# A change to a kernel

A Trainium2 kernel in raw Bass for eight cores. Each change is traced through the code before it is run; then its result is given, and at the end why.

## The inputs

From the reference program:

~~~python
D_MODEL = 1024
BATCH = 8
SEQ = 8192
DEPTH = 1
DEC_BATCH = 16
DEC_SEQ = 32
CHUNK = 64
D_MIX = D_MODEL
D_POOL = D_MIX // 2
D_HG = D_MIX - D_POOL
POOL_WINDOWS = (2, 4, 8, 16)
N_POOL_GROUPS = len(POOL_WINDOWS)
POOL_GROUP = D_POOL // N_POOL_GROUPS
POOL_HIST = max(POOL_WINDOWS) - 1
HG_HEAD_DIM = 128
HG_HEADS = D_HG // HG_HEAD_DIM
D_IN = D_POOL + 4 * D_HG
D_FF = -(-8 * D_MODEL // (3 * 256)) * 256
EPS = 1e-6
def setup_inputs(seed: int = 0) -> dict:
    key = jax.random.key(seed)
    ks = jax.random.split(key, 20)
    f32 = jnp.float32
    def nrm(k, shape, scale):
        return jax.random.normal(k, shape, f32) * scale
    return {
        "x_prompt": nrm(ks[0], (BATCH, SEQ, D_MODEL), 1.0),
        "x_sample": nrm(ks[1], (DEC_BATCH, DEC_SEQ, D_MODEL), 1.0),
        "cache_pool": nrm(ks[2], (DEPTH, DEC_BATCH, POOL_HIST, D_POOL), 1.0),
        "state_hgrn": nrm(ks[3], (DEPTH, DEC_BATCH, HG_HEADS, HG_HEAD_DIM, HG_HEAD_DIM), 0.5),
        "g_pre_mix": 1.0 + nrm(ks[4], (DEPTH, D_MODEL), 0.05),
        "w_in": nrm(ks[5], (DEPTH, D_MODEL, D_IN), D_MODEL ** -0.5),
        "w_pool": nrm(ks[6], (DEPTH, N_POOL_GROUPS, POOL_GROUP, POOL_GROUP), POOL_GROUP ** -0.5),
        "pool_scale": 1.0 + nrm(ks[7], (DEPTH, D_POOL), 0.05),
        "lb_logits": nrm(ks[8], (DEPTH + 1, D_HG), 0.5),
        "g_hg_norm": 1.0 + nrm(ks[9], (DEPTH, HG_HEAD_DIM), 0.05),
        "w_out": nrm(ks[10], (DEPTH, D_MIX, D_MODEL), D_MIX ** -0.5),
        "g_post_mix": 1.0 + nrm(ks[11], (DEPTH, D_MODEL), 0.05),
        "g_pre_ffn": 1.0 + nrm(ks[12], (DEPTH, D_MODEL), 0.05),
        "w_gate": nrm(ks[13], (DEPTH, D_MODEL, D_FF), D_MODEL ** -0.5),
        "w_up": nrm(ks[14], (DEPTH, D_MODEL, D_FF), D_MODEL ** -0.5),
        "w_down": nrm(ks[15], (DEPTH, D_FF, D_MODEL), D_FF ** -0.5),
        "g_post_ffn": 1.0 + nrm(ks[16], (DEPTH, D_MODEL), 0.05),
    }
~~~

## The kernel

This version passes the check below. Parts that the changes do not touch are left out, as marked.

~~~python
from contextlib import ExitStack
import numpy as np
import concourse.bass as bass
import concourse.mybir as mybir
from concourse.bass_utils import run_bass_kernel_spmd
F32 = mybir.dt.float32
BF16 = mybir.dt.bfloat16
AF = mybir.ActivationFunctionType
ALU = mybir.AluOpType
D = 1024
DIN = 2560
DFF = 2816
NFC = DFF // 128
SEQ = 8192
TT = 512
NT_FULL = SEQ // TT
CH = 32
EPS = 1e-6
NSLOT = 4
# ... lines 20 to 22 left out
RD = float(D) ** 0.5
RH = float(128) ** 0.5
# ... lines 25 to 29 left out
    maskneg = np.where((s // CH == t // CH) & (s <= t), -1.0, 0.0).astype(np.float32)
    band = np.zeros((128, 4, 128), np.float32)
    band0 = np.zeros((128, 4, 128), np.float32)
    bandp = np.zeros((128, 4, 16), np.float32)
# ... lines 34 to 39 left out
    bands_s = np.zeros((64, 2, 4, 64), np.float32)
# ... lines 41 to 50 left out
def ns(t):
    return 1 if t == 0 else 4
def pt(t):
    return 64 if t == 0 else 128
def tk(t):
# ... lines 56 to 61 stand in the diff
def w_units(t, b):
    if b in ("q", "f"):
        return [("W", t, b, i) for i in range(4)]
# ... lines 65 to 78 stand in the diff
    cast = [("N1C", t, j) for j in range(ns(t))]
    tr = [("N1T", t, j) for j in range(ns(t))]
# ... lines 81 to 85 left out
    return out
# ... lines 87 to 93 stand in the diff
        side.setdefault(int(first + k * step), []).extend(it)
def merge(main, side):
    out = []
    for k, it in enumerate(main):
        out.append(it)
        out += side.get(k, [])
    for k in sorted(side):
        if k >= len(main):
# ... lines 102 to 174 stand in the diff
    for fc in range(NFC):
# ... lines 176 to 179 left out
    side = {}
    t1, t2 = p + 1, p + 2
# ... lines 182 to 194 left out
    if t2 <= NT:
        side.setdefault(2, []).append(("XL", t2))
# ... lines 197 to 205 stand in the diff
    t1, t2 = p + 1, p + 2
    main = []
    side = {}
# ... lines 209 to 216 stand in the diff
            side.setdefault(2 * j + 5, []).append(("N2S", t1, j))
            side.setdefault(2 * j + 7, []).append(("N2C", t1, j))
# ... lines 219 to 221 left out
    for k, (nh, b) in enumerate(((0, 0), (0, 1), (0, 2), (1, 0), (1, 1), (1, 2))):
# ... lines 223 to 230 left out
        for j in range(4):
# ... lines 232 to 236 left out
            if b == 2 and nh == 1:
# ... lines 238 to 244 stand in the diff
    return merge(main, side)
# ... lines 246 to 250 left out
    if it[0] in ("G", "U"):
# ... lines 252 to 255 left out
def place_blocks(items):
    num, keys, begin, end = {}, [], [], []
    for i, it in enumerate(items):
# ... lines 259 to 267 left out
    ins = {}
    for n, (key, rep) in enumerate(keys):
        free = end[n - NSLOT] + 1 if n >= NSLOT else 0
        assert free <= begin[n], (n, key, free, begin[n])
        if 2 <= n < NSLOT:
# ... lines 273 to 280 stand in the diff
    out = []
    for i, it in enumerate(items):
# ... lines 283 to 297 left out
    def wait_ge(self, sem, val):
        if val > self.top.get(sem.name, 0):
            self.top[sem.name] = val
            self.h.wait_ge(sem, val)
def build_program(NT=NT_FULL):
# ... lines 303 to 310 left out
    def sb(name, shape, dt):
        return stack.enter_context(nc.sbuf_tensor(name, list(shape), dt))
# ... lines 313 to 318 left out
    gpre_d = din("g_pre_mix", [D])
    win_d = din("w_in", [D, DIN])
    wpool_d = din("w_pool", [4, 128, 128])
    pscale_d = din("pool_scale", [512])
    lbl_d = din("lb_logits", [2, 512])
    ghg_d = din("g_hg_norm", [128])
    wout_d = din("w_out", [D, D])
    gpm_d = din("g_post_mix", [D])
    gffn_d = din("g_pre_ffn", [D])
# ... lines 328 to 331 left out
    cid_d = din("c_ident", [128, 128])
    cmk_d = din("c_maskneg", [128, 128])
    cbd_d = din("c_band", [128, 512])
    cb0_d = din("c_band0", [128, 512])
    cbp_d = din("c_bandp", [128, 64])
    cbs_d = din("c_bands_s", [64, 512])
# ... lines 338 to 347 left out
    xb = [sb(f"xb{i}", [128, 4, D], F32) for i in range(3)]
# ... lines 349 to 351 left out
    actF_p = sb("actF", [128, 8, TT], BF16)
# ... lines 353 to 355 left out
    sgg_p = sb("sgg", [128, 4, 512], BF16)
    ufp = sb("ufp", [128, 512], F32)
# ... lines 358 to 364 stand in the diff
    dec_p = sb("dec", [128, 4, 16], F32)
    dec_s = sb("dec_s", [128, 4, 2], F32)
    attm = sb("attm", [128, 4, 128], BF16)
    yhg = sb("yhg", [128, 512], BF16)
    yT_p = sb("yT", [128, 8, TT], BF16)
    hT_p = sb("hT", [128, NFC, TT], BF16)
# ... lines 371 to 380 stand in the diff
    band = sb("band", [128, 4, 128], BF16)
    bandp = sb("bandp", [128, 4, 16], BF16)
# ... lines 383 to 386 left out
    gpre, gffn, pscale = cst[:, 0:8], cst[:, 8:16], cst[:, 16:20]
    lbt = cst[:, 20:28].rearrange("p (a h) -> p a h", a=2)
# ... lines 389 to 395 stand in the diff
    u_s, hist, v_s, sgg_s = hT_p[0:64, 7, :], hT_p[0:64, 8, :], hT_p[0:64, 9, :], hT_p[0:64, 10, :]
    qf_s = late(11, 1)[:, 0:256].rearrange("p (h n) -> p h n", h=4)
    nkT_s = late(11, 1)[:, 256:512].rearrange("p (h n) -> p h n", h=4)
    band0 = late(12, 1).rearrange("p (g d) -> p g d", g=4)
    bands_s = late(13, 1)[0:64, :].rearrange("p (a g n) -> p a g n", a=2, g=4)
# ... lines 401 to 406 stand in the diff
    for it in items:
        k = it[0] + it[2] if it[0] == "W" else it[0]
        count[k] = count.get(k, 0) + 1
# ... lines 410 to 416 stand in the diff
        bank_prev[key] = on_bank.get(b)
        on_bank[b] = key
    for it in items:
        k = it[0]
        if k == "W":
            put(rotation["W"] % 3 if it[1] < 2 else (4, 7)[rotation["W"] % 2], it)
            rotation["W"] += 1
        elif k in ("G", "U"):
# ... lines 425 to 442 stand in the diff
            put(0, it)
        elif k == "WF":
# ... lines 445 to 450 left out
    for it in items:
        if it[0] in ("N1C", "N2C"):
# ... lines 453 to 456 left out
        if it[0] in ("N1S", "N2S", "FQ", "OS", "DQ"):
            jk_prev[it] = on_jk
            on_jk = it
    gate_no = {}
    for it in items:
# ... lines 462 to 467 stand in the diff
            ends[num[block_of(it)]] = it
# ... lines 469 to 471 left out
    for it in items:
# ... lines 473 to 481 left out
    names = ["const_dve", "const_act", "const_pool", "wpt_full", "wpt_evac",
# ... lines 483 to 495 stand in the diff
    ld_ring = [sem(f"ld_ring{i}") for i in range(NSLOT)]
# ... lines 497 to 514 left out
    def v_of(t, j):
        return v_s if t == 0 else v_bf[:, j, :]
    def sgg_of(t, j):
        return sgg_s if t == 0 else sgg_p[:, j, :]
    def qf_of(t):
        return qf_s if t == 0 else qf_p[:, :, :]
# ... lines 521 to 524 left out
    def S_of(t, c):
        return S_s[c] if t == 0 else S32[:, :, :]
# ... lines 527 to 533 stand in the diff
        return bank(key).bitcast(BF16)
# ... lines 535 to 573 left out
    def scratch(key):
# ... lines 575 to 578 left out
        if key[0] == "wgu":
# ... lines 580 to 585 stand in the diff
        return 24 + 4 * (no("OS", t, j) % 2)
    def block_no(it):
        return num[block_of(it)]
    def tensor_program(h):
        q = Mono(h)
        def take(key):
            if bank_prev[key] is not None:
                s_, v_ = evac_of(bank_prev[key])
                q.wait_ge(s_, v_)
        def weights(it):
# ... lines 596 to 601 left out
            if key[0] == "wout":
                q.wait_ge(S["fold_evac"], 4 * no("WF", key[1]))
            return ring[n % NSLOT]
        q.wait_ge(S["const_dve"], 1)
# ... lines 606 to 620 stand in the diff
                P = pt(t)
                a = "n1" if k == "N1T" else "n2"
# ... lines 623 to 647 left out
            elif k == "E":
                t, j = it[1], it[2]
# ... lines 650 to 655 stand in the diff
                    for g in range(4):
# ... lines 657 to 681 left out
            elif k == "A":
                t, j = it[1], it[2]
# ... lines 684 to 690 stand in the diff
                    ins = h.matmul(bv[0:P, hd, 0:P], nkT_of(t)[:, hd, cols], qf_of(t)[:, hd, cols],
# ... lines 692 to 707 stand in the diff
                P = pt(t)
                q.wait_ge(S["a_evac"], no("A", t, j))
                q.wait_ge(S["wv_evac"], no("W", t, "v", j))
                take(it)
                bv = bank(it).rearrange("p (h v) -> p h v", h=4)
                for hd in range(4):
                    ins = h.matmul(bv[0:P, hd, :], attm[0:P, hd, 0:P], v_of(t, j)[0:P, hd * 128:(hd + 1) * 128],
# ... lines 715 to 732 stand in the diff
                P = pt(t)
                q.wait_ge(S["oy_done"], no("OY", t, j))
# ... lines 735 to 749 left out
                ins.then_inc(S["f_full"], 1)
# ... lines 751 to 757 stand in the diff
                for kc in range(8):
# ... lines 759 to 775 left out
    def scalar_program(h):
# ... lines 777 to 781 left out
        def free_xn(it):
            prev = xn_prev[it]
# ... lines 784 to 794 stand in the diff
                                       scale=pscale[:, g:g + 1])
# ... lines 796 to 818 left out
            elif k == "W":
                t, b, i = it[1], it[2], it[3]
                P, T = pt(t), tk(t)
                q.wait_ge(S[f"w{b}_full"], no(*it))
                if b == "q":
# ... lines 824 to 832 stand in the diff
                    if t == 0 or (t == NT and i == 3):
                        if t > 0:
                            q.wait_ge(S["st_misc"], 64)
                        h.activation(ufp[0:P, :], bank(it)[0:P, :], AF.Copy).then_inc(S["ufp_done"], 1)
                    h.activation(u_of(t, i)[0:P, :], bank(it)[0:P, :], AF.Copy).then_inc(S["wu_evac"], 1)
# ... lines 838 to 855 left out
            elif k == "SB":
                c = it[2]
                q.wait_ge(S["ld_sh"], 32)
                h.activation(Sbf[c][:, :, :], S_s[c], AF.Copy).then_inc(S["sb_bf"], 1)
            elif k == "S" and it[1] > 0:
# ... lines 861 to 876 stand in the diff
                    ins = h.activation(junk[0:P, hd * 128:(hd + 1) * 128], bv[0:P, hd, :], AF.Square,
# ... lines 878 to 916 left out
            elif k == "DQ":
# ... lines 918 to 923 left out
                h.activation(junk[0:P, 0:512], bank(key)[0:P, :], AF.Square, accum_out=stat_of(t)[0:P, col:col + 1]).then_inc(
# ... lines 925 to 949 stand in the diff
            elif k in ("N1T", "N2T"):
# ... lines 951 to 956 left out
                h.tensor_tensor(dst[:, :, j * 128:j * 128 + P],
                                bank16(it).rearrange("p (c t) -> p c t", t=128)[:, :, 0:P],
                                g8.unsqueeze(2).to_broadcast([128, 8, P]), ALU.mult).then_inc(S[a + "_evac"], 1)
# ... lines 960 to 968 stand in the diff
                h.tensor_scalar(f[:, 0:T], f[:, 0:T], lc1[:, hd:hd + 1], lc0[:, hd:hd + 1], ALU.mult, ALU.add).then_inc(
                    S["ga_f"], 1)
                q.wait_ge(S["ga_f"], gn + 1)
                if gn > 0:
# ... lines 973 to 991 stand in the diff
            elif k == "A":
# ... lines 993 to 1006 stand in the diff
                elif chunk(t, j, c) > 0:
                    q.wait_ge(S["s_mul"], no(*it) - 1)
                    q.wait_ge(S["s_bf"], chunk(t, j, c))
                cg = 4 * j + c
                h.tensor_tensor(Sx, Sx, bank(("P", t, j, c)).rearrange("p (h v) -> p h v", h=4), ALU.subtract).then_inc(
# ... lines 1012 to 1058 left out
            elif k == "DQ":
# ... lines 1060 to 1063 left out
                if nh == 0:
# ... lines 1065 to 1067 left out
                    else:
                        q.wait_ge(S["f_x"], no("FR", min(t + 1, NT), 3))
                        if t >= 2:
                            q.wait_ge(S["d_x"], no("DX", t - 1, j))
                        dst = fb[:, j, :]
                    h.tensor_tensor(dst[0:P, :], bank(key)[0:P, :], gpf_bc[0:P, 0:512], ALU.mult).then_inc(
                        S["d_evac"], 1)
# ... lines 1075 to 1080 stand in the diff
                        S["d_evac"], 1)
# ... lines 1082 to 1091 left out
    def gpsimd_program(h):
# ... lines 1093 to 1098 left out
        h.memset(hist32, 0.0).then_inc(S["hist_zero"], 1)
        h.memset(mhalf, -0.5)
# ... lines 1101 to 1111 stand in the diff
                sv = ring[s][:]
# ... lines 1113 to 1128 left out
                elif key[0] == "wdn":
                    nh, b = key[1]
                    nf = nfc_of(b)
                    h.dma_start(out=sv[:, 0:nf * 512].rearrange("p (k n) -> p k n", k=nf),
                                in_=wd_d[b * 1024:b * 1024 + nf * 128, nh * 512:(nh + 1) * 512].rearrange(
# ... lines 1134 to 1142 stand in the diff
            elif k == "N1R":
                t = it[1]
                q.wait_ge(S["n1_sq"], no("N1S", t, ns(t) - 1))
# ... lines 1146 to 1154 left out
            elif k == "OS":
# ... lines 1156 to 1169 stand in the diff
                q.wait_ge(S["d_ss"], no(*it))
                h.tensor_tensor(stat_of(t)[0:P, 60 + j:61 + j], stat_of(t)[0:P, 56 + j:57 + j], mhalf[0:P, 0:1], ALU.pow).then_inc(
                    S["d_rstd"], 1)
                q.wait_ge(S["d_x"], no(*it))
                if t == 0:
                    h.dma_start(out=ys_d, in_=xs_sb[:, :]).then_inc(S["st_ys"], 16)
                else:
                    r0 = (t - 1) * TT + j * 128
                    h.dma_start(out=y_d[r0:r0 + 128, :], in_=x_of(t, j)).then_inc(st_y[t % 3][j], 16)
# ... lines 1179 to 1184 stand in the diff
            h.dma_start(out=dst, in_=src, allow_slow_non_contiguous=True).then_inc(S["ld_const"], 16)
        q.wait_ge(S["hist_zero"], 1)
        for c in range(2):
            h.dma_start(out=hist32[32 * c + 17:32 * c + 32, :], in_=cpool_d[c]).then_inc(S["ld_cpool"], 16)
# ... lines 1189 to 1191 left out
        for it in items:
# ... lines 1193 to 1213 left out
            elif k == "XL":
# ... lines 1215 to 1222 stand in the diff
            elif k == "SO":
                c = it[2]
                q.wait_ge(S["s_mul"], no("S", 0, 0, c))
                h.dma_start(out=nhs_d[c].rearrange("h k v -> k h v"), in_=S_s[c]).then_inc(S["st_misc"], 16)
# ... lines 1227 to 1237 left out
        q.wait_ge(S["st_misc"], 96)
        q.wait_ge(S["st_ys"], 16)
        for t in range(max(NT - 2, 1), NT + 1):
            for j in range(4):
# ... lines 1242 to 1253 stand in the diff
        def _(h):
# ... lines 1255 to 1276 left out
    consts = make_consts()
# ... lines 1278 to 1303 left out
~~~

## The check

Each version is built for the chip and then run in the instruction-level simulator with its race detector on. The run must end, and the outputs must be finite and agree with the reference within bounds. A version can fail by a data race, a semaphore race, a deadlock, NaN or inf, wrong values, a read of memory that it has not written, or a refusal by the build. The simulator fills memory that was never written with NaN and refuses most reads of bytes that still belong to an earlier tile.

## Change 1, to the kernel above

~~~diff
--- before.py
+++ after.py
@@ -56,6 +56,8 @@
     return 64 if t == 0 else TT
 def ncj(t):
     return pt(t) // CH
+def pair_of(t, k):
+    return range(2 * k, 2 * k + 2)
 def nfc_of(b):
     return 8 if b < 2 else 6
 WB = {"u": 0, "q": 1, "f": 2, "v": 3, "g": 4}
@@ -65,14 +67,10 @@
     return [("W", t, b, j) for j in range(ns(t))]
 def sub_pieces(t, j):
     if t == 0:
-        return [[("A", 0, 0), ("P", 0, 0, 0), ("P", 0, 0, 1)], [("S", 0, 0, 0), ("S", 0, 0, 1), ("O", 0, 0)],
-                [("Q", 0, 0, 0), ("Q", 0, 0, 1), ("OS", 0, 0)]]
-    out = [[("A", t, j), ("P", t, j, 0)], [("P", t, j, 1), ("S", t, j, 0)], [("O", t, j), ("Q", t, j, 0)],
-           [("P", t, j, 2), ("S", t, j, 1)], [("Q", t, j, 1)], [("P", t, j, 3), ("S", t, j, 2)],
-           [("Q", t, j, 2)], [("S", t, j, 3)], [("Q", t, j, 3), ("OS", t, j)]]
-    if t == 1 and j == 0:
-        out[2] = [("O", t, j)]
-    return out
+        return [[("A", 0, 0), ("P", 0, 0, 0)], [("S", 0, 0, 0), ("S", 0, 0, 1), ("O", 0, 0)],
+                [("Q", 0, 0), ("OS", 0, 0)]]
+    return [[("A", t, j), ("P", t, j, 0)], [("S", t, j, 0)], [], [("S", t, j, 1), ("P", t, j, 1)], [],
+            [("S", t, j, 2), ("O", t, j)], [], [("Q", t, j), ("S", t, j, 3)], [("OS", t, j)]]
 def norm1(t):
     out = [[("N1S", t, j)] for j in range(ns(t))]
     out += [[("N1R", t)]]
@@ -87,7 +85,7 @@
 def gates(t):
     out = []
     for h in range(4):
-        out += [[("GA", t, h)], [("GB", t, h)]]
+        out += [[("GA", t, h), ("GM", t, h)], [("GB", t, h)]]
     return out
 def spread(side, items, first, step):
     for k, it in enumerate(items):
@@ -102,73 +100,88 @@
             out += side[k]
     return out
 def mix2(t):
-    out = []
-    for j in range(ns(t)):
-        out.append([("E", t, j)])
-    for j in range(ns(t)):
-        out.append([("NK", t, j)])
+    out = [[("NK", t, 0)]]
     for j in range(ns(t)):
         pieces = sub_pieces(t, j)
         if j > 0:
             pieces[2] = pieces[2] + [("OY", t, j - 1)]
             pieces[4] = pieces[4] + [("TL", t, j - 1)]
+        if j + 1 < ns(t):
+            pieces[6] = pieces[6] + [("NK", t, j + 1)]
+        pieces[7] = pieces[7] + [("E", t, j)]
         out += pieces
+    out += [[], [], [("OY", t, ns(t) - 1)], [], [("TL", t, ns(t) - 1)]]
     return out
 def plan_start():
-    out = [("WPT",), ("N1S", 0, 0), ("N1R", 0), ("N1C", 0, 0), ("N1T", 0, 0)]
+    out = [("N1S", 0, 0), ("N1R", 0), ("N1C", 0, 0), ("N1T", 0, 0)]
     for grp in norm1(1):
         out += grp
-    out += w_units(0, "q") + w_units(1, "q")
+    out += [("LB",), ("WPT",)]
     for i in range(4):
         out += [("W", 0, "f", i), ("GA", 0, i), ("GB", 0, i)]
     for i in range(4):
         out += [("W", 1, "f", i), ("GA", 1, i), ("GB", 1, i)]
+    for t in (0, 1):
+        for i in range(4):
+            out += [("W", t, "q", i), ("GM", t, i)]
     out += w_units(0, "v") + w_units(1, "v")
-    out += [("NK", 0, 0), ("SB", 0, 0), ("SB", 0, 1)]
-    subs0 = sub_pieces(0, 0)
+    out += [("SB", 0, 0), ("SB", 0, 1), ("NK", 0, 0)]
+    sub_s = sub_pieces(0, 0)
     subs = [sub_pieces(1, j) for j in range(4)]
     wg = w_units(0, "g") + w_units(1, "g")
     wu = w_units(0, "u") + w_units(1, "u")
-    for grp in subs0:
-        out += grp
-    out += [("SO", 0, 0), ("SO", 0, 1)]
-    out += [("NK", 1, j) for j in range(4)]
+    out += sub_s[0] + [("NK", 1, 0)] + sub_s[1]
     for k, grp in enumerate(subs[0]):
         out += grp
+        if k == 0:
+            out += sub_s[2]
+        if k == 3:
+            out += [("SO", 0, 0), ("SO", 0, 1), ("OY", 0, 0)]
+        if k == 4:
+            out += [("TL", 0, 0)]
         if k < 5:
             out.append(wg[k])
-    out += [("OY", 0, 0), ("TL", 0, 0)]
+        if k == 6:
+            out.append(("NK", 1, 1))
     for k, grp in enumerate(subs[1]):
         out += grp
-        if k == 1:
+        if k == 2:
             out.append(("OY", 1, 0))
-        if k == 3:
+        if k == 4:
             out.append(("TL", 1, 0))
         if k < 5:
             out.append(wu[k])
-    out += [("UO", 0), ("E", 0, 0)]
+        if k == 6:
+            out.append(("NK", 1, 2))
+    out += [("UO", 0), ("HI",), ("E", 0, 0)]
     for k, grp in enumerate(subs[2]):
         out += grp
-        if k == 1:
+        if k == 2:
             out.append(("OY", 1, 1))
-        if k == 3:
+        if k == 4:
             out.append(("TL", 1, 1))
-        if k < 4:
-            out.append(("E", 1, k))
+        if k == 6:
+            out.append(("NK", 1, 3))
+        if k == 8:
+            out.append(("WF", 0))
+        if k in (1, 3, 5, 7):
+            out.append(("E", 1, k // 2))
     out += [("GAIN",)]
     for k, grp in enumerate(subs[3]):
         out += grp
-        if k == 1:
+        if k == 2:
             out.append(("OY", 1, 2))
-        if k == 3:
+        if k == 4:
             out.append(("TL", 1, 2))
+        if k == 6:
+            out.append(("WF", 1))
     out += [("F", 0, 0, 0), ("F", 0, 0, 1), ("FQ", 0, 0), ("OY", 1, 3), ("FR", 0, 0)]
-    out += [("F", 1, 0, 0), ("F", 1, 0, 1), ("FQ", 1, 0), ("N2S", 0, 0), ("TL", 1, 3)]
-    out += [("F", 1, 1, 0), ("F", 1, 1, 1), ("FQ", 1, 1), ("N2C", 0, 0), ("FR", 1, 0)]
-    out += [("F", 1, 2, 0), ("F", 1, 2, 1), ("FQ", 1, 2), ("N2T", 0, 0), ("N2S", 1, 0), ("FR", 1, 1)]
-    out += [("F", 1, 3, 0), ("F", 1, 3, 1), ("FQ", 1, 3), ("N2S", 1, 1), ("N2C", 1, 0), ("FR", 1, 2), ("N2T", 1, 0),
-            ("N2C", 1, 1), ("N2S", 1, 2), ("FR", 1, 3), ("N2T", 1, 1), ("N2C", 1, 2), ("N2S", 1, 3), ("N2T", 1, 2),
-            ("N2C", 1, 3), ("N2T", 1, 3)]
+    out += [("F", 1, 1, 0), ("F", 1, 1, 1), ("FQ", 1, 1), ("N2S", 0, 0), ("TL", 1, 3)]
+    out += [("F", 1, 0, 0), ("F", 1, 0, 1), ("FQ", 1, 0), ("N2C", 0, 0), ("FR", 1, 1)]
+    out += [("F", 1, 3, 0), ("F", 1, 3, 1), ("FQ", 1, 3), ("N2T", 0, 0), ("N2S", 1, 1), ("FR", 1, 0)]
+    out += [("F", 1, 2, 0), ("F", 1, 2, 1), ("FQ", 1, 2), ("N2S", 1, 0), ("N2C", 1, 1), ("FR", 1, 3), ("N2T", 1, 1),
+            ("N2C", 1, 0), ("N2S", 1, 3), ("FR", 1, 2), ("N2T", 1, 0), ("N2C", 1, 3), ("N2S", 1, 2), ("N2T", 1, 3),
+            ("N2C", 1, 2), ("N2T", 1, 2)]
     return out
 def plan_a(p, NT):
     main = []
@@ -197,9 +210,9 @@
         for j in range(4):
             side.setdefault((18 + 2 * j) * per, []).append(("N1S", t2, j))
         side.setdefault(25 * per, []).append(("N1R", t2))
-        for k, hs in enumerate((28, 29, 34, 38)):
+        for k, hs in enumerate((26, 28, 33, 36)):
             side.setdefault(hs * per, []).append(("N1C", t2, k))
-        for k, hs in enumerate((32, 37, 40, 42)):
+        for k, hs in enumerate((30, 34, 37, 43)):
             side.setdefault(hs * per, []).append(("N1T", t2, k))
     return merge(main, side)
 def plan_b(p, NT):
@@ -209,8 +222,6 @@
     if t1 <= NT:
         for j in range(4):
             main += [("F", t1, j, 0), ("F", t1, j, 1)]
-        side.setdefault(0, []).append(("OY", t1, 3))
-        side.setdefault(4, []).append(("TL", t1, 3))
         for j in range(4):
             side.setdefault(2 * j + 1, []).append(("FQ", t1, j))
             side.setdefault(2 * j + 3, []).append(("FR", t1, j))
@@ -238,7 +249,7 @@
                 side.setdefault(len(main) - 1, []).append(("DX", p, j))
             if wb == "f":
                 at = len(main) - 1 + 2 * j
-                side.setdefault(at, []).append(("GA", t2, j))
+                side.setdefault(at, []).extend([("GA", t2, j), ("GM", t2, j)])
                 side.setdefault(at + 2, []).append(("GB", t2, j))
     if withw and t2 == NT:
         side.setdefault(len(main), []).append(("UO", t2))
@@ -273,8 +284,6 @@
             free = items.index(("N1R", 1)) + 1
         if rep == 1:
             ins.setdefault(free, []).append(("LC", n))
-            if key[0] == "wout":
-                ins.setdefault(free, []).append(("WF", key[1]))
             ins.setdefault(begin[n], []).append(("ST", n))
         else:
             ins.setdefault(free, []).append(("LR", n))
@@ -358,7 +367,6 @@
     th = [sb(f"th{i}", [128, TT], F32) for i in range(3)]
     tR = sb("tR", [128, TT], F32)
     tE1 = sb("tE1", [128, TT], F32)
-    tE2 = sb("tE2", [128, TT], F32)
     qf_p = sb("qf", [128, 4, TT], BF16)
     nkT_p = sb("nkT", [128, 4, TT], BF16)
     nk = sb("nk", [128, 4, 512], BF16)
@@ -371,10 +379,11 @@
     hT_s = sb("hT_s", [128, NFC, 64], BF16)
     sgate = [sb(f"sgate{i}", [128, TT], BF16) for i in range(2)]
     S32 = sb("S32", [128, 4, 128], F32)
-    Sbf = [sb(f"Sbf{i}", [128, 4, 128], BF16) for i in range(2)]
+    Sbf = [sb(f"Sbf{i}", [128, 4, 128], BF16) for i in range(4)]
     ring = [sb(f"ring{i}", [128, 4096], BF16) for i in range(NSLOT)]
     fb = sb("fb", [128, 4, 512], F32)
     fb1 = sb("fb1", [128, 512], F32)
+    tE2 = fb1
     junk = sb("junk", [128, D], BF16)
     ident = sb("ident", [128, 128], BF16)
     maskneg = sb("maskneg", [128, 128], F32)
@@ -389,7 +398,7 @@
     lbv, lc0, lc1, ghg, mhalf = cst[:, 28:32], cst[:, 32:36], cst[:, 36:40], cst[:, 40:41], cst[:, 41:45]
     def late(chunk, n):
         return hT_p[:, chunk:chunk + n, :].rearrange("p a n -> p (a n)")
-    tmpw = hT_p[:, 0:4, :]
+    tmpw = [hT_p[:, 0:4, :], fb[:, 0:2, :].bitcast(BF16)]
     wpT = late(4, 1).rearrange("p (g d) -> p g d", g=4)
     wpool = late(5, 1).rearrange("p (g d) -> p g d", g=4)
     actT_s = late(6, 1).rearrange("p (k n) -> p k n", k=8)
@@ -401,6 +410,7 @@
     S_s = [late(14 + 2 * c, 2).bitcast(F32).rearrange("p (h n) -> p h n", h=4) for c in range(2)]
     hist32 = late(18, 2).bitcast(F32)[0:64, :]
     stc = xb[2]
+    cE_s = late(20, 2).bitcast(F32)
     psum = stack.enter_context(nc.psum_tensor("psum", [128, 8, 512], F32))
     items, num, blocks = place_blocks(plan(NT))
     count, where = {}, {}
@@ -410,7 +420,7 @@
         where[it] = count[k]
     def no(*it):
         return where[it]
-    rotation = {"F": 0, "W": 0, "GU": 0, "P": 0, "O": 0}
+    rotation = {"W": 0, "GU": 0, "P": 0}
     bank_of, bank_prev, on_bank = {}, {}, {}
     def put(b, key):
         bank_of[key] = b
@@ -425,18 +435,17 @@
             put(rotation["GU"] % 3, it)
             rotation["GU"] += 1
         elif k == "O":
-            put(3 + rotation["O"] % 2, it)
-            rotation["O"] += 1
+            put(3, it)
         elif k == "P":
-            put(6 + rotation["P"] % 2, it)
-            rotation["P"] += 1
+            for c in pair_of(it[1], it[3]):
+                put((4, 6, 7)[rotation["P"] % 3], (k, it[1], it[2], c))
+                rotation["P"] += 1
         elif k in ("A", "E", "NK", "TL", "N1T"):
             put(5, it)
         elif k == "N2T":
             put(5 if it[1] == 2 else 5 + it[2] % 2, it)
         elif k == "F":
-            put(2 * (rotation["F"] % 2) + it[3], it)
-            rotation["F"] += it[3]
+            put(2 * (it[2] % 2) + it[3], it)
         elif k == "D" and it[3] == 0:
             put(6 if it[1] == 0 else it[4], (k, it[1], it[2], it[4]))
         elif k == "WPT":
@@ -462,6 +471,12 @@
         if it[0] == "GA":
             gate_no[it[1:]] = len(gate_no)
     gate_key = {v: k for k, v in gate_no.items()}
+    gb_before, dx_before = {}, {}
+    ngb = ndx = 0
+    for it in items:
+        gb_before[it], dx_before[it] = ngb, ndx
+        ngb += it[0] == "GB"
+        ndx += it[0] == "DX"
     ends = {}
     for it in items:
         if block_of(it) is not None:
@@ -483,13 +498,13 @@
              "n1_sq", "n1_e", "n1_rstd", "n1_xn", "n1t_full", "n1t_evac",
              "n2_sq", "n2_e", "n2_rstd", "n2_xn", "n2t_full", "n2t_evac",
              "wq_full", "wq_evac", "wf_full", "wf_evac", "wv_full", "wv_evac", "wu_full", "wu_evac",
-             "wg_full", "wg_evac", "ga_f", "ga_r", "ga_scan", "gb_rec", "gb_nk", "gq_mul", "gq_dec",
+             "wg_full", "wg_evac", "ga_f", "ga_r", "ga_scan", "gb_rec", "gb_nk", "gq_mul", "gq_dec", "lb_done", "hist_ld",
              "e_full", "e_evac", "nk_full", "nk_evac", "a_full", "a_evac", "p_full", "o_full", "q_full",
              "s_sub", "s_mul", "s_bf", "sb_bf", "os_sq", "os_e", "os_rstd", "oy_done", "tl_full", "tl_evac",
              "f_full", "f_sq", "f_evac", "f_e", "f_rstd", "f_x", "g_full", "g_evac", "u_full", "u_hm",
              "d_full", "d_sq", "d_evac", "d_ss", "d_rstd", "d_x",
              "fold_full", "fold_evac", "ld_fold", "ufp_done", "hist_zero", "hist_done", "gain",
-             "ld_const", "ld_gain", "ld_xs", "ld_cpool", "ld_sh", "st_misc", "st_ys"]
+             "ld_ident", "ld_const", "ld_gain", "ld_xs", "ld_cpool", "ld_sh", "st_misc", "st_ys"]
     S = {n: sem(n) for n in names}
     ld_x = [[sem(f"ld_x{i}_{j}") for j in range(4)] for i in range(3)]
     st_y = [[sem(f"st_y{i}_{j}") for j in range(4)] for i in range(3)]
@@ -527,7 +542,7 @@
     def chunk(t, j, c):
         return 16 * (t - 1) + 4 * j + c
     def sb_of(t, j, c):
-        return Sbf[c] if t == 0 else Sbf[(chunk(t, j, c) - 1) % 2]
+        return Sbf[c] if t == 0 else Sbf[(chunk(t, j, c) - 1) % 4]
     def bank(key):
         return psum[:, bank_of[key], :]
     def bank16(key):
@@ -580,6 +595,18 @@
             return wgu_s[key[1]].rearrange("p a k n -> p (a k n)"), 4096
         nh, b = key[1]
         return wdn_s[nh, b, :, 0:nfc_of(b), :].rearrange("p k n -> p (k n)"), nfc_of(b) * 512
+    def f_of(t, hd):
+        if t == 0:
+            return cE_s[:, 256 + hd * 64:320 + hd * 64]
+        if t == 1:
+            return xb[0][:, 2 + hd // 2, (hd % 2) * 512:(hd % 2) * 512 + 512]
+        return th[gate_no[(t, hd)] % 3][:, :]
+    def E1_of(t, hd):
+        if t == 0:
+            return cE_s[:, hd * 64:hd * 64 + 64]
+        if t == 1:
+            return xb[0][:, hd // 2, (hd % 2) * 512:(hd % 2) * 512 + 512]
+        return tE1[:, :]
     def stat_of(t):
         return stat[:, 80:160] if t == 0 else stat[:, 0:80]
     def os_at(t, j):
@@ -606,15 +633,17 @@
         for it in items:
             k = it[0]
             if k == "WPT":
+                q.wait_ge(S["const_dve"], 2)
                 for g in range(4):
                     ins = h.transpose(bank16(it)[:, g * 128:(g + 1) * 128], wpool[:, g, :], ident[:, :])
                 ins.then_inc(S["wpt_full"], 1)
             elif k == "WF":
                 q.wait_ge(S["wpt_evac"], 1)
-                q.wait_ge(S["ld_fold"], 16 * no("WF", it[1]))
+                q.wait_ge(S["ld_fold"], 32)
+                wp_x = tmpw[it[1]].rearrange("p a (b n) -> p (a b) n", n=512)
                 for g in range(4):
                     take(("WF", it[1], g))
-                    h.matmul(bank(("WF", it[1], g)), wpT[:, g, :], tmpw[:, g, :], start=True, stop=True).then_inc(
+                    h.matmul(bank(("WF", it[1], g)), wpT[:, g, :], wp_x[:, g, :], start=True, stop=True).then_inc(
                         S["fold_full"], 1)
             elif k in ("N1T", "N2T"):
                 t, j = it[1], it[2]
@@ -650,6 +679,7 @@
                 q.wait_ge(S["wu_evac"], no("W", t, "u", j))
                 if t == 0:
                     q.wait_ge(S["hist_done"], 1)
+                q.wait_ge(S["const_dve"], 3)
                 take(it)
                 if t == 0:
                     bv = bank(it)[:, 0:256].rearrange("p (g t) -> p g t", g=4)
@@ -684,7 +714,7 @@
                 P = pt(t)
                 cols = slice(j * 128, j * 128 + P)
                 q.wait_ge(S["gb_nk"], no("GB", t, 3))
-                q.wait_ge(S["gq_mul"], no("GA", t, 3))
+                q.wait_ge(S["gq_mul"], no("GM", t, 3))
                 take(it)
                 bv = bank(it).rearrange("p (h t) -> p h t", h=4)
                 for hd in range(4):
@@ -692,16 +722,17 @@
                                    start=True, stop=True, skip_group_check=True)
                 ins.then_inc(S["a_full"], 1)
             elif k == "P":
-                t, j, c = it[1:]
-                rows = slice(c * CH, (c + 1) * CH)
+                t, j, half = it[1:]
                 q.wait_ge(S["nk_evac"], no("NK", t, j))
                 q.wait_ge(S["wv_evac"], no("W", t, "v", j))
-                take(it)
-                bv = bank(it).rearrange("p (h v) -> p h v", h=4)
+                for c in pair_of(t, half):
+                    take(("P", t, j, c))
                 for hd in range(4):
                     hc = slice(hd * 128, (hd + 1) * 128)
-                    ins = h.matmul(bv[:, hd, :], nk[rows, j, hc], v_of(t, j)[rows, hc], start=True, stop=True,
-                                   skip_group_check=True, tile_position=(c * CH, 0))
+                    for c in pair_of(t, half):
+                        rows = slice(c * CH, (c + 1) * CH)
+                        ins = h.matmul(bank(("P", t, j, c))[:, hc], nk[rows, j, hc], v_of(t, j)[rows, hc],
+                                       start=True, stop=True, skip_group_check=True, tile_position=(c * CH, 0))
                 ins.then_inc(S["p_full"], 1)
             elif k == "O":
                 t, j = it[1], it[2]
@@ -715,18 +746,19 @@
                                    start=(hd == 0), stop=False, skip_group_check=True)
                 ins.then_inc(S["o_full"], 1)
             elif k == "Q":
-                t, j, c = it[1:]
+                t, j = it[1], it[2]
                 if t == 0:
-                    q.wait_ge(S["sb_bf"], no("SB", 0, c))
+                    q.wait_ge(S["sb_bf"], 2)
                 else:
-                    g = chunk(t, j, c) - 1
-                    q.wait_ge(S["s_bf"], g + 1)
+                    q.wait_ge(S["s_bf"], chunk(t, j, 3))
                 bv = bank(("O", t, j)).rearrange("p (h v) -> p h v", h=4)
-                tok = j * 128 + c * CH
+                live = [c for c in range(ncj(t)) if t == 0 or chunk(t, j, c) > 0]
                 for hd in range(4):
-                    ins = h.matmul(bv[c * CH:(c + 1) * CH, hd, :], qf_of(t)[:, hd, tok:tok + CH],
-                                   sb_of(t, j, c)[:, hd, :], start=False, stop=(c == ncj(t) - 1),
-                                   skip_group_check=True, tile_position=(0, c * CH))
+                    for c in live:
+                        tok = j * 128 + c * CH
+                        ins = h.matmul(bv[c * CH:(c + 1) * CH, hd, :], qf_of(t)[:, hd, tok:tok + CH],
+                                       sb_of(t, j, c)[:, hd, :], start=False, stop=True,
+                                       skip_group_check=True, tile_position=(0, c * CH))
                 ins.then_inc(S["q_full"], 1)
             elif k == "TL":
                 t, j = it[1], it[2]
@@ -751,7 +783,7 @@
             elif k in ("G", "U"):
                 t, fc = it[1], it[2]
                 T = tk(t)
-                q.wait_ge(S["n2t_evac"], no("N2T", t, ns(t) - 1))
+                q.wait_ge(S["n2t_evac"], max(no("N2T", t, j) for j in range(ns(t))))
                 sv = weights(it)[:].rearrange("p (a k n) -> p a k n", a=2, k=8)
                 take(it)
                 lo = (fc % 2) * 128
@@ -784,11 +816,12 @@
             if prev is not None:
                 a = "n1t_full" if prev[0] == "N1C" else "n2t_full"
                 q.wait_ge(S[a], no(prev[0][0:2] + "T", prev[1], prev[2]))
-        q.wait_ge(S["const_dve"], 1)
-        h.activation(lbv, lbv, AF.Tanh, scale=0.5).then_inc(S["const_act"], 1)
         for it in items:
             k = it[0]
-            if k == "WPT":
+            if k == "LB":
+                q.wait_ge(S["const_dve"], 2)
+                h.activation(lbv, lbv, AF.Tanh, scale=0.5).then_inc(S["const_act"], 1)
+            elif k == "WPT":
                 q.wait_ge(S["wpt_full"], 1)
                 for g in range(4):
                     ins = h.activation(wpT[:, g, :], bank16(it)[:, g * 128:(g + 1) * 128], AF.Copy,
@@ -824,9 +857,9 @@
                     h.activation(qf_of(t)[:, i, 0:T], bank(it)[:, 0:T], AF.Silu).then_inc(S["wq_evac"], 1)
                 elif b == "f":
                     gn = gate_no[(t, i)]
-                    if gn >= 3:
+                    if gn >= 11:
                         q.wait_ge(S["gb_nk"], no("GB", *gate_key[gn - 3]))
-                    h.activation(th[gn % 3][:, 0:T], bank(it)[:, 0:T], AF.Tanh, scale=0.5).then_inc(S["wf_evac"], 1)
+                    h.activation(f_of(t, i)[:, 0:T], bank(it)[:, 0:T], AF.Tanh, scale=0.5).then_inc(S["wf_evac"], 1)
                 elif b == "v":
                     h.activation(v_of(t, i)[0:P, :], bank(it)[0:P, :], AF.Copy).then_inc(S["wv_evac"], 1)
                 elif b == "u":
@@ -861,16 +894,15 @@
                 t, j, c = it[1:]
                 g = chunk(t, j, c)
                 q.wait_ge(S["s_mul"], no(*it))
-                if g < 2:
-                    q.wait_ge(S["q_full"], no("Q", 0, 0, g))
+                if g < 3:
+                    q.wait_ge(S["q_full"], no("Q", 0, 0))
                 else:
-                    pc = chunk(t, j, c) - 1
-                    q.wait_ge(S["q_full"], no("Q", 1 + pc // 16, pc % 16 // 4, pc % 4))
-                h.activation(Sbf[g % 2][:, :, :], S32[:, :, :], AF.Copy).then_inc(S["s_bf"], 1)
+                    q.wait_ge(S["q_full"], no("Q", 1 + (g - 3) // 16, (g - 3) % 16 // 4))
+                h.activation(Sbf[g % 4][:, :, :], S32[:, :, :], AF.Copy).then_inc(S["s_bf"], 1)
             elif k == "OS":
                 t, j = it[1], it[2]
                 P = pt(t)
-                q.wait_ge(S["q_full"], no("Q", t, j, ncj(t) - 1))
+                q.wait_ge(S["q_full"], no("Q", t, j))
                 free_junk(it)
                 bv = bank(("O", t, j)).rearrange("p (h v) -> p h v", h=4)
                 for hd in range(4):
@@ -925,25 +957,29 @@
                     S["d_sq"], 1)
     def vector_program(h):
         q = Mono(h)
-        q.wait_ge(S["ld_const"], 16 * NCONST)
+        q.wait_ge(S["ld_ident"], 32)
         h.tensor_copy(ident[:, :], stc[:, 0, 0:128])
-        h.tensor_copy(wpool.rearrange("p g d -> p (g d)"), stc[:, 0, 512:1024])
-        h.tensor_copy(band[:].rearrange("p g t -> p (g t)"), stc[:, 1, 0:512])
-        h.tensor_copy(band0.rearrange("p g t -> p (g t)"), stc[:, 1, 512:1024])
-        h.tensor_copy(bandp[:].rearrange("p g t -> p (g t)"), stc[:, 2, 0:64])
-        h.tensor_copy(bands_s.rearrange("p a g t -> p (a g t)"), stc[0:64, 2, 512:1024])
-        h.tensor_scalar(gpre, gpre, RD, None, ALU.mult)
-        h.tensor_scalar(gffn, gffn, RD, None, ALU.mult)
-        h.tensor_scalar(ghg, ghg, RH, None, ALU.mult)
-        h.tensor_tensor(lbv, lbt[:, 0, :], lbt[:, 1, :], ALU.subtract).then_inc(S["const_dve"], 1)
-        q.wait_ge(S["const_act"], 1)
+        h.tensor_scalar(gpre, gpre, RD, None, ALU.mult).then_inc(S["const_dve"], 1)
+        q.wait_ge(S["const_dve"], 1)
         q.wait_ge(S["const_pool"], 1)
-        h.tensor_scalar(lc1, lbv, -0.25, 0.25, ALU.mult, ALU.add)
-        h.tensor_scalar(lc0, lbv, 0.25, 0.75, ALU.mult, ALU.add).then_inc(S["const_dve"], 1)
-        q.wait_ge(S["const_dve"], 2)
         for it in items:
             k = it[0]
-            if k == "GAIN":
+            if k == "LB":
+                q.wait_ge(S["ld_const"], 16 * NCONST)
+                h.tensor_copy(wpool.rearrange("p g d -> p (g d)"), stc[:, 0, 512:1024])
+                h.tensor_scalar(gffn, gffn, RD, None, ALU.mult)
+                h.tensor_scalar(ghg, ghg, RH, None, ALU.mult)
+                h.tensor_tensor(lbv, lbt[:, 0, :], lbt[:, 1, :], ALU.subtract).then_inc(S["const_dve"], 1)
+                h.tensor_copy(band[:].rearrange("p g t -> p (g t)"), stc[:, 1, 0:512])
+                h.tensor_copy(band0.rearrange("p g t -> p (g t)"), stc[:, 1, 512:1024])
+                h.tensor_copy(bandp[:].rearrange("p g t -> p (g t)"), stc[:, 2, 0:64])
+                h.tensor_copy(bands_s.rearrange("p a g t -> p (a g t)"), stc[0:64, 2, 512:1024]).then_inc(
+                    S["const_dve"], 1)
+                q.wait_ge(S["const_act"], 1)
+                h.tensor_scalar(lc1, lbv, -0.25, 0.25, ALU.mult, ALU.add)
+                h.tensor_scalar(lc0, lbv, 0.25, 0.75, ALU.mult, ALU.add).then_inc(S["lb_done"], 1)
+                q.wait_ge(S["lb_done"], 1)
+            elif k == "GAIN":
                 q.wait_ge(S["ld_gain"], 32)
                 h.tensor_scalar(gpm_bc[:, :], gpm_bc[:, :], RD, None, ALU.mult)
                 h.tensor_scalar(gpf_bc[:, :], gpf_bc[:, :], RD, None, ALU.mult).then_inc(S["gain"], 1)
@@ -960,9 +996,8 @@
             elif k == "GA":
                 t, hd = it[1], it[2]
                 T = tk(t)
-                n = T // CH
                 gn = gate_no[(t, hd)]
-                f = th[gn % 3]
+                f, E1 = f_of(t, hd), E1_of(t, hd)
                 r3 = tR[:, 0:T].rearrange("p (c t) -> p c t", t=CH)
                 f3 = f[:, 0:T].rearrange("p (c t) -> p c t", t=CH)
                 q.wait_ge(S["wf_evac"], no("W", t, "f", hd))
@@ -973,19 +1008,21 @@
                     q.wait_ge(S["ga_scan"], gn)
                 h.tensor_copy(r3[:, :, 0:1], f3[:, :, 0:1]).then_inc(S["ga_r"], 1)
                 q.wait_ge(S["ga_r"], gn + 1)
-                if gn > 0:
+                if t >= 2:
                     q.wait_ge(S["gq_dec"], gn)
                     q.wait_ge(S["gb_rec"], gn)
-                h.tensor_tensor_scan(tE1[:, 0:T], f[:, 0:T], tR[:, 0:T], 0.0, ALU.mult, ALU.max).then_inc(S["ga_scan"], 1)
+                h.tensor_tensor_scan(E1[:, 0:T], f[:, 0:T], tR[:, 0:T], 0.0, ALU.mult, ALU.max).then_inc(S["ga_scan"], 1)
             elif k == "GB":
                 t, hd = it[1], it[2]
                 T = tk(t)
                 gn = gate_no[(t, hd)]
-                f = th[gn % 3]
+                f, E1 = f_of(t, hd), E1_of(t, hd)
                 q.wait_ge(S["ga_scan"], gn + 1)
                 if gn > 0:
                     q.wait_ge(S["gb_nk"], gn)
-                h.reciprocal(tE2[:, 0:T], tE1[:, 0:T]).then_inc(S["gb_rec"], 1)
+                if dx_before[it] > 0:
+                    q.wait_ge(S["d_x"], dx_before[it])
+                h.reciprocal(tE2[:, 0:T], E1[:, 0:T]).then_inc(S["gb_rec"], 1)
                 q.wait_ge(S["gb_rec"], gn + 1)
                 h.scalar_tensor_tensor(nkT_of(t)[:, hd, 0:T], f[:, 0:T], 1.0, tE2[:, 0:T], ALU.subtract,
                                        ALU.mult).then_inc(S["gb_nk"], 1)
@@ -993,14 +1030,16 @@
                 t, j = it[1], it[2]
                 P = pt(t)
                 q.wait_ge(S["a_full"], no(*it))
+                if no(*it) > 1:
+                    q.wait_ge(S["o_full"], no(*it) - 1)
                 h.tensor_tensor(attm[0:P, :, 0:P], bank(it).rearrange("p (h t) -> p h t", h=4)[0:P, :, 0:P],
                                 maskneg[0:P, 0:P].unsqueeze(1).to_broadcast([P, 4, P]), ALU.mult).then_inc(
                                     S["a_evac"], 1)
             elif k == "S":
                 t, j, c = it[1:]
                 Sx = S_of(t, c)
-                q.wait_ge(S["p_full"], no("P", t, j, c))
-                q.wait_ge(S["gq_dec"], no("GA", t, 3))
+                q.wait_ge(S["p_full"], no("P", t, j, c // 2))
+                q.wait_ge(S["gq_dec"], no("GM", t, 3))
                 if t == 0:
                     q.wait_ge(S["ld_sh"], 32)
                     q.wait_ge(S["sb_bf"], no("SB", 0, c))
@@ -1075,6 +1114,7 @@
                 else:
                     h.tensor_scalar(stat_of(t)[0:P, 56 + j:57 + j], stat_of(t)[0:P, 48 + 2 * j:49 + 2 * j],
                                     stat_of(t)[0:P, 49 + 2 * j:50 + 2 * j], DEPS, ALU.add, ALU.add).then_inc(S["d_ss"], 1)
+                    q.wait_ge(S["gb_nk"], gb_before[it])
                     if no("DX", t, j) > 1:
                         q.wait_ge(S["d_x"], no("DX", t, j) - 1)
                     h.tensor_tensor(fb1[0:P, :], bank(key)[0:P, :], gpf_bc[0:P, 512:1024], ALU.mult).then_inc(
@@ -1101,11 +1141,12 @@
         h.memset(tR[:, :], 0.0)
         h.memset(S32[:, :, :], 0.0).then_inc(S["const_pool"], 1)
         q.wait_ge(S["const_pool"], 1)
-        q.wait_ge(S["ld_cpool"], 32)
-        h.tensor_copy(hist, hist32).then_inc(S["hist_done"], 1)
         for it in items:
             k = it[0]
-            if k == "LC":
+            if k == "HI":
+                q.wait_ge(S["ld_cpool"], 32)
+                h.tensor_copy(hist, hist32).then_inc(S["hist_done"], 1)
+            elif k == "LC":
                 n = it[1]
                 key = blocks[n][0]
                 s = n % NSLOT
@@ -1134,9 +1175,7 @@
                                     "(k p) n -> p k n", p=128)).then_inc(ld_cast[s], 16)
                 else:
                     cols = slice(key[1] * 512, (key[1] + 1) * 512)
-                    if key[1] == 1:
-                        q.wait_ge(S["fold_full"], 4)
-                    h.dma_start(out=tmpw, in_=wout_d[0:512, cols].rearrange("(k p) n -> p k n", p=128)).then_inc(
+                    h.dma_start(out=tmpw[key[1]].rearrange("p a (b n) -> p (a b) n", n=512), in_=wout_d[0:512, cols].rearrange("(k p) n -> p k n", p=128)).then_inc(
                         S["ld_fold"], 16)
                     h.dma_start(out=sv.rearrange("p (k n) -> p k n", k=8)[:, 4:8, :],
                                 in_=wout_d[512:1024, cols].rearrange("(k p) n -> p k n", p=128)).then_inc(ld_cast[s], 16)
@@ -1156,14 +1195,15 @@
                 t, j = it[1], it[2]
                 q.wait_ge(S["os_sq"], no(*it))
                 rstd(t, os_at(t, j), 40 + os_at(t, j), 48 + os_at(t, j), 4, HEPS, S["os_e"], no(*it), S["os_rstd"])
-            elif k == "GA":
+            elif k == "GM":
                 t, hd = it[1], it[2]
                 T = tk(t)
-                q.wait_ge(S["ga_scan"], no(*it))
+                E1 = E1_of(t, hd)
+                q.wait_ge(S["ga_scan"], no("GA", t, hd))
                 q.wait_ge(S["wq_evac"], no("W", t, "q", hd))
-                h.tensor_tensor(qf_of(t)[:, hd, 0:T], qf_of(t)[:, hd, 0:T], tE1[:, 0:T], ALU.mult).then_inc(S["gq_mul"], 1)
+                h.tensor_tensor(qf_of(t)[:, hd, 0:T], qf_of(t)[:, hd, 0:T], E1[:, 0:T], ALU.mult).then_inc(S["gq_mul"], 1)
                 h.tensor_copy(dec_of(t)[:, hd, 0:T // CH],
-                              tE1[:, 0:T].rearrange("p (c t) -> p c t", t=CH)[:, :, CH - 1]).then_inc(S["gq_dec"], 1)
+                              E1[:, 0:T].rearrange("p (c t) -> p c t", t=CH)[:, :, CH - 1]).then_inc(S["gq_dec"], 1)
             elif k == "DX":
                 t, j = it[1], it[2]
                 P = pt(t)
@@ -1179,6 +1219,9 @@
     def sync_program(h):
         q = Mono(h)
         h.dma_start(out=xs_sb[:, :], in_=xs_d).then_inc(S["ld_xs"], 16)
+        h.dma_start(out=stc[:, 0, 0:128], in_=cid_d).then_inc(S["ld_ident"], 16)
+        h.dma_start(out=gpre, in_=gpre_d.rearrange("(k p) -> p k", p=128), allow_slow_non_contiguous=True).then_inc(
+            S["ld_ident"], 16)
         for j in range(4):
             h.dma_start(out=x_of(1, j), in_=x_d[j * 128:(j + 1) * 128, :]).then_inc(ld_x[1][j], 16)
         for dst, src in consts:
@@ -1215,8 +1258,11 @@
                 t = it[1]
                 for j in range(4):
                     if t == 2:
-                        q.wait_ge(S["const_dve"], 1)
-                    elif t > 3:
+                        q.wait_ge(S["const_dve"], 3)
+                    elif t == 3:
+                        q.wait_ge(S["gq_dec"], no("GM", 1, 3))
+                        q.wait_ge(S["gb_nk"], no("GB", 1, 3))
+                    else:
                         q.wait_ge(st_y[t % 3][j], 16 * x_turn(t - 3))
                     r0 = (t - 1) * TT + j * 128
                     h.dma_start(out=x_of(t, j), in_=x_d[r0:r0 + 128, :]).then_inc(ld_x[t % 3][j], 16)
@@ -1242,12 +1288,11 @@
                 q.wait_ge(st_y[t % 3][j], 16 * x_turn(t))
         for s in range(NSLOT):
             q.wait_ge(st_ring[s], 16 * store_cnt[s])
-    consts = [(stc[:, 0, 0:128], cid_d), (maskneg[:, :], cmk_d), (stc[:, 1, 0:512], cbd_d),
-              (stc[:, 1, 512:1024], cb0_d), (stc[:, 2, 0:64], cbp_d), (stc[0:64, 2, 512:1024], cbs_d),
+    consts = [(gffn, gffn_d.rearrange("(k p) -> p k", p=128)), (lbt, lbl_d.rearrange("r (h p) -> p r h", p=128)),
+              (pscale, pscale_d.rearrange("(g p) -> p g", p=128)), (ghg, ghg_d.rearrange("(p a) -> p a", a=1)),
               (stc[:, 0, 512:1024].rearrange("p (g d) -> p g d", g=4), wpool_d.rearrange("g c d -> c g d")),
-              (gpre, gpre_d.rearrange("(k p) -> p k", p=128)), (gffn, gffn_d.rearrange("(k p) -> p k", p=128)),
-              (pscale, pscale_d.rearrange("(g p) -> p g", p=128)), (lbt, lbl_d.rearrange("r (h p) -> p r h", p=128)),
-              (ghg, ghg_d.rearrange("(p a) -> p a", a=1))]
+              (maskneg[:, :], cmk_d), (stc[:, 1, 0:512], cbd_d), (stc[:, 1, 512:1024], cb0_d),
+              (stc[:, 2, 0:64], cbp_d), (stc[0:64, 2, 512:1024], cbs_d)]
     NCONST = len(consts)
     with nc.Block() as block:
         @block.tensor
~~~

### Trace

1. Hunks in order.
 - `pair_of`; `sub_pieces`: P per pair of chunks, one Q per subtile; NK, E, OY and TL staged; OY/TL of subtile 3 moved from `plan_b` into `mix2`.
 - `plan_start`: order becomes f, q, v, g, u; new items `LB`, `HI`, `GM`, explicit `WF`; F order (0,0),(1,1),(1,0),(1,3),(1,2).
 - `plan_a`: N1C and N1T positions. `plan_b`: GM after GA.
 - Memory: `tE2` aliases `fb1`; Sbf 2 to 4; `tmpw[1]` in `fb`; `cE_s` in hT chunks 20-21; tile 1 gates in `xb[0]`.
 - Banks: O on 3, P over (4,6,7), F by `it[2] % 2`.
 - Waits: const_dve split in three, `lb_done`, `ld_ident`, `gb_before`, `dx_before`, `o_full` before A, XL 3, `ld_fold` 32.

2. Space. Dropping `tE2` frees 2,048 B per partition; two more Sbf of 4*128*2 B cost 2,048 B. Net zero. `late(20, 2)` is 1,024 BF16, or 512 F32: E1 takes 0..255 and f 256..511 at 64 per head. NFC is 22, so chunks 20-21 exist, and the printed late buffers stop at 19. `tmpw[1]` is `fb[:, 0:2, :]` as [128,2,1024] BF16, viewed as [128,4,512], which fits.

3. Start-up constants. Does each reader wait? PE starts on const_dve 1, after ident and gpre. WPT waits 2, after the wpool copy on the same strict-FIFO Vector queue. E waits 3, after the band copies. Scalar's LB waits 2 before tanh of `lbv`; Vector waits const_act, then `lb_done`, before GA reads lc0/lc1. `consts` now has ten entries and ident/gpre count on `ld_ident` (32). maskneg belongs to `ld_const`, awaited in Vector's LB before any A. XL 2 overwrites stc only after const_dve 3. WPT has no `take`, but bank 0 has no earlier user: N1T uses 5. Closed.

4. Blocks. First uses give f=0, q=1, v=2, g=3, u=4, wout0=5, wout1=6, wgu=7. wout0 may load after the last q use, wout1 after the last v use. Both precede `WF 0` (subs[2], k=8), so `ld_fold` 32 arrives without needing a later item. The removed `fold_full` 4 wait guarded the single tmpw, and there are now two. Is fb touched before WF 1 has read it? Its printed writers are D evacuations; F's are left out, but F matmuls are behind WF 1 on PE, where the Trainium skill says matmuls complete in program order.

5. P banks. P(0,0): 4,6. P(1,0,0): 7,4. P(1,0,1): 6,7. P(1,1,0): 4,6. P(1,1,1): 7,4. Does every reuse follow its S? P(1,0,0)'s second chunk needs S(0,0,0), in `sub_s[1]` before it. P(1,0,1) at piece 3 needs S(0,0,1) and S(1,0,0) at piece 1. P(1,1,0) needs S(1,0,1) and S(1,0,2), pieces 3 and 5 of the previous subtile. P(1,1,1) needs S(1,0,3), piece 7, and S(1,1,0). None comes later. The two row tiles of one pair always have different banks; the PSUM page of the Trainium skill says that different row tiles cannot access the same bank at the same time.

6. O in bank 3 alone. O(1,0) at k=5 needs OY(0,0), added at k=3. O(1,1) needs OY(1,0) at k=2. In `mix2`, OY(j-1) is piece 2 and O(j) piece 5. F(1,1,1) on bank 3 needs OY(1,3), listed after FQ(0,0) and before F(1,1). In steady state the trailing OY is within plan_a, before plan_b's F. F pairs alternate 0,1 / 2,3 with each FQ in between. No cycle.

7. Q and state. Q(1,0) waits s_bf 3 and reads chunks 1..3 from Sbf[0..2]. S(g) writes Sbf[g%4], whose old state was read by the Q of chunk g-3. g=0..2 wait Q(0,0); g=3 and g=6 wait Q(1,0); g=7 waits Q(1,1), which precedes S(1,1,3) in its own piece 7 and does not need that state. Last, g=63 waits Q(4,3), also in piece 7. Column tiles write distinct quadrants of bank 3, and O's first matmul with start=True comes first, so Q accumulates. Chunk 0 is skipped by `live`.

8. `attm` is single. Vector's A with number n waits o_full n-1; O at piece 5 precedes the next A. O(0,0) precedes A(1,0) in the list.

9. Gates. Numbers: tile 0 is 0-3, tile 1 is 4-7, tile 2 starts at 8. th is used from 8; gate 11 reuses th[2] of gate 8, matching `gn >= 11`. tE1 is guarded from t=2 by gq_dec and gb_rec at gn. Tiles 0 and 1 have separate E1 and f per head, so GM may trail GB. GM(t,i) follows W q i and orders qf and dec. `xb[0]` is refilled by XL 3 after gq_dec GM(1,3) and gb_nk GB(1,3), the last readers of E1 and f. Apart from XL 2, the other XL items are t>=4, with st_y of t-3.

10. `fb1` as tE2. Can a GB slip between DQ's write of fb1 and the DX that reads it? DX is appended at `len(main) - 1`; DQ's placement is in left-out lines, so adjacency cannot be shown there. GB waits d_x for all earlier DX, and DQ waits gb_nk for all earlier GB, which handles both other directions. Both counts are of earlier items, so neither wait can hang.

11. Reordered start tail. FR, N2S, N2C and N2T keep 1,0,3,2. Each N2S follows its FR: FR(1,1) in line three, N2S(1,1) in line four; FR(1,2), then N2S(1,2). N2T(1,2) is last, and G/U use a max. The printed `no("FR", min(t + 1, NT), 3)` is in the branch shown with t>=1, where the order is 0..3. Tile 0's branch is left out.

12. HI: Pool now copies hist later; E(0,0) waits hist_done and HI precedes it. E evacuates before plan_b's u for the next tile, because E precedes W in the item list, which Scalar follows too.

13. N1C at 26,28,33,36 and N1T at 30,34,37,43: with two normalised buffers C2 follows T0 and C3 follows T1.

14. WF banks are in left-out lines. A bank-3 choice would make WF 0 wait for OY(1,2), which stands behind S(1,3,0) if on Vector; that cannot be settled from print.

15. Nothing printed fails. The riskiest new access is GB's write of `fb1`, ordered by `q.wait_ge(S["d_x"], dx_before[it])` and `q.wait_ge(S["gb_nk"], gb_before[it])`. What remains open is the hidden WF bank (a hang) and hidden DQ placement. The forecast is a pass.

Verdict before the run: it passes the check (chance of passing: 74 in 100).

### Result

The version passed the check.

## Why change 1 passed

A near version read memory that it had not written, or went out of bounds:

~~~text
RuntimeError: Attempt to read data for sbuf tensor actF (id: 13) accessed memory that's partially uninitialized
~~~

From that version to this one:

~~~diff
--- before.py
+++ after.py
@@ -126,10 +126,10 @@
             out += [("W", t, "q", i), ("GM", t, i)]
     out += w_units(0, "v") + w_units(1, "v")
-    out += [("SB", 0, 0), ("SB", 0, 1), ("NK", 0, 0), ("NK", 1, 0)]
+    out += [("SB", 0, 0), ("SB", 0, 1), ("NK", 0, 0)]
     sub_s = sub_pieces(0, 0)
     subs = [sub_pieces(1, j) for j in range(4)]
     wg = w_units(0, "g") + w_units(1, "g")
     wu = w_units(0, "u") + w_units(1, "u")
-    out += sub_s[0] + sub_s[1]
+    out += sub_s[0] + [("NK", 1, 0)] + sub_s[1]
     for k, grp in enumerate(subs[0]):
         out += grp
@@ -784,5 +784,5 @@
                 t, fc = it[1], it[2]
                 T = tk(t)
-                q.wait_ge(S["n2t_evac"], no("N2T", t, ns(t) - 1))
+                q.wait_ge(S["n2t_evac"], max(no("N2T", t, j) for j in range(ns(t))))
                 sv = weights(it)[:].rearrange("p (a k n) -> p a k n", a=2, k=8)
                 take(it)
~~~

The place most easily broken is G/U's wait for the normalised tile. `plan_start` now lists tile 1's second norm as 1, 0, 3, 2. Counted in list order, `("N2T", 0, 0)` is number 1, then `("N2T", 1, 1)` 2, `("N2T", 1, 0)` 3, `("N2T", 1, 3)` 4 and `("N2T", 1, 2)` 5.

The near version waited `no("N2T", t, ns(t) - 1)`, which for t=1 is index 3, so the value is 4. Vector counts `n2t_evac` up as it writes `j * 128:j * 128 + P`. At 4 the block of j=2, columns 256 to 383, may not be written, while G/U read all 512 columns. The message names `actF` and says "partially uninitialized", which fits one missing block. That `actF` is the destination is likely, since the line setting `dst` is left out.

The passing line `max(no("N2T", t, j) for j in range(ns(t)))` gives 5, so all four blocks precede tile 1's first G. The other hunk only moves `("NK", 1, 0)` behind `sub_s[0]`; it changes no N2T count and no wait of G/U. In the kernel before the change tile 1's order was 0 to 3 and index 3 was last, so the same wait sufficed. The rule comes from the code: `no` numbers an item by list position, so an index is the last one only while its item is listed last of the tile. Behaviour on a chip: not run.

The trace in hindsight. Step 11 decided it: "N2T(1,2) is last, and G/U use a max". It closes the real risk, although step 15 names `fb1` as the riskiest access instead.

Step 7 is false in "Last, g=63 waits Q(4,3)": with `NT_FULL` of 16 the last chunk is 16*15+15 = 255, and (255-3)//16 = 15, remainder 12, gives Q(16,3). Q(4,3) is right for g=63, which is not the last.

The pass settles, in the simulator, step 14's doubt over a hang from the hidden WF bank and step 10's over the hidden DQ placement beside GB. Steps 4, 10, 13 and 14 rested partly on left-out lines (F's writers, DQ's place, the number of normalised buffers, WF's banks).

To carry over. When a change reorders items whose semaphore values come from list position, recount every wait that names a fixed index as the last one; here index 3 gives 4 while the last N2T is 5.
